# Two-layer network with pooling, bidirectional delta-rule heads and routed experts

A Trainium2 kernel in raw Bass, and a series of changes to it. Each change is traced through the code, then its result is given.

The kernel runs two layers on five engines in raw Bass, ordered by named semaphores. Layer 1 loops over eight heads; in each, PE, ACT and DVE work on a seven-level matrix inverse (ACT's loop has six levels), PE and DVE then on a recurrence over four row tiles, and at each level of its loop an engine's `beside(n)` callback slips in work, most of it for the next head. That side work shares PSUM banks 6 and 7: `SIDE` numbers each use of a bank within a head, `side6_mm` and `side7_mm` count PE's products, and `side6_read` and `side7_read` count the reads that free the bank. Convolutions run on DVE, Silu and Sqrt on ACT, the k and q squares on Pool, and SP loads weights and decay rows. Setup functions make the same side products for head 0 before the first head starts.

## The inputs

The reference program's inputs, by name, type and shape:

~~~text
x: float32 [1, 256, 1024]
c: float32 [1, 1024]
ctx: float32 [1, 256, 1024]
c_ctx: float32 [1024]
w_mod: float32 [2, 1024, 6144]
b_mod: float32 [2, 6144]
ln_g: float32 [2, 2, 1024]
ln_b: float32 [2, 2, 1024]
pool_w: float32 [1, 4, 256, 256]
pool_scale: float32 [1, 1024]
dn_w_in: float32 [1, 1024, 4128]
dn_conv: float32 [1, 5, 3072]
dn_a_log: float32 [1, 2, 8]
dn_dt_bias: float32 [1, 2, 8]
dn_norm: float32 [1, 128]
dn_w_out: float32 [1, 1024, 1024]
w_router: float32 [1024, 16]
b_router: float32 [16]
w_gate: float32 [2, 16, 1024, 256]
w_up: float32 [2, 16, 1024, 256]
w_down: float32 [2, 16, 256, 1024]
~~~

## The kernel

This version passes the check below. Parts that the changes do not touch are left out, as marked.

~~~python
import math
from contextlib import ExitStack
import concourse.bass as bass
from concourse import mybir
F32 = mybir.dt.float32
I32 = mybir.dt.int32
ALU = mybir.AluOpType
ACT = mybir.ActivationFunctionType
AXX = mybir.AxisListType.X
P = 128
D = 1024
KD = D // P
SEQ = 256
CTX = 256
GRID_W = 64
DEPTH = 2
HALF = P // 2
MT = SEQ // HALF
XT = SEQ // P
N_GROUPS = 4
PER_GROUP = 4
N_EXPERTS = N_GROUPS * PER_GROUP
FE = D // 4
FC = FE // P
WINDOWS = (2, 4, 8, 16)
NW = len(WINDOWS)
PG = D // NW
HEADS = 8
TAPS = 5
ALPHA = (2.0 * DEPTH) ** 0.25
LN_EPS = 1e-5
L2_EPS = 1e-6
BANK = 512
NCH = 6 * D // BANK
SHIFT1, SCALE1, GATE1, SHIFT2, SCALE2, GATE2 = range(6)
CONV_ROWS = TAPS * 3 * D // P
C_IDENT, C_ONES, C_UPPER, C_UPPER_IN, C_LOWER_IN, C_IOTA = 0, 1, 2, 3, 4, 5
C_NEG_F, C_NEG_B = 9, 10
C_LEVEL_F, C_LEVEL_B = 11, 18
N_CONST = 25
LEVELS = 7
def declare(nc, ctx):
# ... lines 43 to 45 left out
    def sb(name, shape, dt=F32):
        return ctx.enter_context(nc.sbuf_tensor(name, shape, dt))
# ... lines 48 to 60 left out
    m.ps = ctx.enter_context(nc.psum_tensor("banks", [P, 8, BANK], F32))
# ... lines 62 to 118 left out
def build(nc, in_x, in_c, in_ctx, in_c_ctx, in_w_mod, in_b_mod,
# ... lines 120 to 123 left out
    with ExitStack() as ctx:
# ... lines 125 to 127 left out
        def s(name):
            if name not in sems:
                sems[name] = ctx.enter_context(nc.semaphore(name))
            return sems[name]
        L0 = Layer(0, MT, tuple(range(MT)))
        L1 = Layer(1, XT, (0, 2))
        LN_BASE = {"ln0a_": 0, "ln0b_": MT, "ln1a_": 2 * MT, "ln1b_": 2 * MT + XT}
        H_BASE = {"ln0a_": 0, "ln1a_": MT}
# ... lines 136 to 138 left out
        def sp_mod(sp, i, layer, first):
            for j in range(3):
                n = 3 * (i - 4 * layer) + j
                if not first:
                    sp.wait_ge(s("mod_mm"), 3 * i + j - 2)
                sp.dma_start(v.mod_ring[j],
                             in_w_mod[layer].rearrange("(k p) n -> p k n", p=P)[:, :, bass.ds(n * BANK, BANK)]
                             ).then_inc(s(f"mod_w{j}"), 16)
                if not first:
                    sp.wait_ge(s("mod_biased"), 3 * i + j - 2)
                sp.dma_start(m.bias[:, j, :],
                             in_b_mod[layer][bass.ds(n * BANK, BANK)].partition_broadcast(P)
                             ).then_inc(s(f"mod_b{j}"), 16)
# ... lines 152 to 165 left out
        def pool_mod(pool, i, layer):
            for j in range(3):
# ... lines 168 to 170 left out
                dst = m.mod[:, bass.ds(n * BANK, BANK)]
                pool.tensor_tensor(dst, dst, m.bias[:, j, :], ALU.add).then_inc(s("mod_biased"), 1)
        def dve_norm(dve, tag, n, xt, y, y_wait, gate, mod_next, ln_wait):
            b = n % 2
# ... lines 175 to 195 left out
            ln_wait()
            dve.wait_ge(s("ln_normed"), c + 1)
            dve.tensor_tensor(tmp, tmp, m.ln[:, 0, :], ALU.mult).then_inc(s("ln_gained"), 1)
            dve.wait_ge(s("ln_gained"), c + 1)
            dve.tensor_tensor(x, tmp, m.ln[:, 1, :], ALU.add).then_inc(s("ln_x"), 1)
            if mod_next is not None:
                dve_modulate(dve, tag, n, xt, n, mod_next)
        def dve_modulate(dve, tag, n, xt, ht, which):
            c = LN_BASE[tag] + n
            dve.wait_ge(s("ln_x"), c + 1)
            h = m.h[:, ht, :]
            hc = H_BASE[tag] + n
# ... lines 208 to 211 left out
        def act_norm(act, tag, n, xt):
            b = n % 2
            c = LN_BASE[tag] + n
            act.wait_ge(s("ln_var"), c + 1)
            act.activation(v.std[:, b:b + 1], v.mean_var[:, b, 1:2], ACT.Sqrt, bias=v.eps).then_inc(s("ln_std"), 1)
            act.wait_ge(s("ln_centre"), c + 1)
            act.activation(v.tmp[:, b, :], m.x[:, xt, :], ACT.Identity, bias=v.shift_ln[:, b:b + 1],
                           scale=v.rstd[:, b:b + 1]).then_inc(s("ln_normed"), 1)
        v.eps = LN_EPS
        v.l2_eps = L2_EPS
# ... lines 222 to 230 left out
        def sp_expert(sp, L, e, half):
            srcs = (w_gate_flat, w_up_flat, w_down_flat)
            for w, dst in zip(srcs, expert_dst(half)):
                rows = D if w is not w_down_flat else FE
                base = (L.n * N_EXPERTS + e) * rows
                src = w[bass.ds(base, rows), :].rearrange("(k p) f -> p k f", p=P)
                sp.dma_start(dst, src).then_inc(s(L.tag + f"w{half}"), 16)
        def group_counts(eng, g):
            nt = eng.value_load(m.meta[0:1, bass.ds(g, 1)], min_val=1, max_val=MT)
# ... lines 240 to 253 left out
        def sp_moe_drained(sp, L):
            nt, tb = group_counts(sp, N_GROUPS - 1)
            sp.wait_ge(s(L.tag + "down"), 4 * tb + 4 * nt)
# ... lines 257 to 296 left out
        def dve_router(dve, L):
            t_ = L.tag
            T, E, G, Q = L.tiles, N_EXPERTS, N_GROUPS, PER_GROUP
# ... lines 300 to 369 left out
        def pe_moe(pe, L):
            t_ = L.tag
            T = L.tiles
# ... lines 373 to 431 left out
        def act_moe(act, L):
            t_ = L.tag
            T = L.tiles
# ... lines 435 to 456 left out
        def dve_moe(dve, L):
            t_ = L.tag
            T = L.tiles
# ... lines 460 to 531 left out
        TT = (CTX + SEQ) // P
        CT = CTX // P
        ORDER = ((0, 1, 2, 3), (1, 0, 3, 2))
        a = m.arena
        at = [0]
        def take(n, shape=None, **kw):
            r = a[:, at[0]:at[0] + n]
            at[0] += n
            return r.rearrange(shape, **kw) if shape else r
        pad = [take(2 * 260, "p (s n) -> p s n", s=2), take(2 * 260, "p (s n) -> p s n", s=2),
               take(260, "p (s n) -> p s n", s=1)]
        kT = [take(512) for _ in range(2)]
        qT = [take(256) for _ in range(2)]
        vT = take(512)
        k_rows = take(512, "p (t n) -> p t n", t=TT)
        v_rows = take(512, "p (t n) -> p t n", t=TT)
        q_square = take(256)
        square = take(256, "p (t n) -> p t n", t=XT)
        exp_q = take(512, "p (d n) -> p d n", d=2)
        qT_dec = [take(256) for _ in range(2)]
        decay = [take(512, "p (t n) -> p t n", t=TT) for _ in range(2)]
        NBT = [take(512, "p (t n) -> p t n", t=TT) for _ in range(2)]
        QK = [take(256, "p (t n) -> p t n", t=XT) for _ in range(2)]
        X = [take(512, "p (t n) -> p t n", t=TT) for _ in range(2)]
        XTr = [take(512, "p (t n) -> p t n", t=TT) for _ in range(2)]
        Pm = [take(512, "p (t n) -> p t n", t=TT) for _ in range(2)]
        state = [take(128) for _ in range(2)]
        rest = [take(128) for _ in range(2)]
        v_new = [take(128) for _ in range(2)]
        v_dec = rest
        z_silu = take(256, "p (t n) -> p t n", t=XT)
        z_gate = take(256, "p (t n) -> p t n", t=XT)
        o_rows = take(256, "p (t n) -> p t n", t=XT)
        norm_g = take(128)
        taps = take(128)
        w_ab = take(256, "p (k n) -> p k n", k=KD)
        NV = 2 * HEADS
        gc, neg_eg, beta, bdec, g_last, gate_a, total, soft = [take(64) for _ in range(8)]
        dt_b, a_neg = take(16), take(16)
        o_ss, o_rs = take(2), take(2)
        assert at[0] <= 14336, at[0]
        conv_rows = k_rows.rearrange("p t n -> p (t n)")[0:CONV_ROWS, 0:P]
        abT = exp_q.rearrange("p d n -> p (d n)")[0:2 * NV, :]
        gcT = Pm[0][0:TT * NV, 0, :]
        along = m.x[:, 1, :].rearrange("p (d t n) -> p d t n", d=2, t=TT)
        k_square, norm = m.x[:, 3, 0:BANK], m.x[:, 3, BANK:2 * BANK]
        gc_dram = nc.dram_tensor("decay_rows", (TT * NV, P), F32).ap()
# ... lines 579 to 587 left out
        DIRS = (0, 1)
        LAST = LEVELS - 1
        RP = marks([(k, st, d) for st in range(TT) for k in ("kS", "v", "S") for d in DIRS
                    if not (k == "kS" and st == 0) and not (k == "S" and st == TT - 1)])
        RD = marks([(k, st, d) for st in range(TT) for ks in (("r",), ("vd", "vn"), ("S",)) for d in DIRS for k in ks
                    if not (k == "r" and st == 0) and not (k in ("vd", "S") and st == TT - 1)
                    and not (k == "vn" and st < CT)])
        def bank(n):
            return m.ps[:, n, :]
        def bank4(n):
            return m.ps[:, n, :].rearrange("p (t n) -> p t n", t=TT)
        def P_bank(d):
            return 3 * d
        def sp_heads_first(sp):
            sp.dma_start(conv_rows, in_dn_conv[0].rearrange("j (c n) -> (j c) n", n=P)).then_inc(s("dn_small"), 16)
            sp.dma_start(w_ab, in_dn_w_in[0].rearrange("(k p) n -> p k n", p=P)[:, :, 4 * D:4 * D + 2 * NV]
                         ).then_inc(s("dn_small"), 16)
            sp.dma_start(dt_b, in_dn_dt_bias[0].rearrange("d h -> (d h)").partition_broadcast(P)).then_inc(s("dn_small"), 16)
            sp.dma_start(a_neg, in_dn_a_log[0].rearrange("d h -> (d h)").partition_broadcast(P)).then_inc(s("dn_small"), 16)
            sp.dma_start(norm_g, in_dn_norm[0].partition_broadcast(P)).then_inc(s("dn_small"), 16)
        def sp_head(sp, h, b):
            w = in_dn_w_in[0].rearrange("(k p) n -> p k n", p=P)
            for j, c in enumerate((1, 2, 0, 3)):
                sp.dma_start(head_w[b][:, j, :, :], w[:, :, bass.ds(c * D + h * P, P)]).then_inc(s(f"head_w{b}"), 16)
        SIDE = {"k_rows": (6, 0), "k+": (6, 1), "out-": (6, 2), "q+": (6, 3), "k_norm+": (6, 4), "kk+": (6, 5),
                "v_rows": (7, 0), "v+": (7, 1), "z+": (7, 2), "q_norm+": (7, 3), "qk+": (7, 4)}
        AHEAD = {"k+": 0, "v+": 0, "q+": 1, "z+": 1, "k_norm+": 2, "q_norm+": 2, "kk+": 3, "qk+": 3}
        SETUP = -1
        def side(key, h, use=None):
            b, n = SIDE[key]
            if isinstance(h, int) and h == SETUP:
                return b, AHEAD[key]
            return b, (6 if b == 6 else 5) * h + 4 + (n if use is None else use)
        def side_free(pe, key, h, use=None):
            b, n = side(key, h, use)
            if not (isinstance(n, int) and n == 0):
                pe.wait_ge(s(f"side{b}_read"), n)
        def side_made(mm, key, h):
            mm.then_inc(s(f"side{side(key, h)[0]}_mm"), 1)
        def side_wait(eng, key, h, use=None):
            b, n = side(key, h, use)
            eng.wait_ge(s(f"side{b}_mm"), n + 1)
        def side_done(ins, key, h):
            ins.then_inc(s(f"side{side(key, h)[0]}_read"), 1)
        PROJ = ("k+", "v+", "q+", "z+")
        def pe_project(pe, h, b, j):
            nxt = h + 1
            if j == 0:
                pe.wait_ge(s(f"head_w{b}"), 64 * ((nxt - b) // 2) + 64 if isinstance(h, int) else 32 * (nxt - b) + 64)
            side_free(pe, PROJ[j], h)
            w = head_w[b][:, j, :, :]
            if j < 3:
                n0 = 0 if j < 2 else CTX
                for k in range(KD):
                    mm = pe.matmul(bank(6 + j % 2)[:, 0:CTX + SEQ - n0], w[:, k, :], m.hT[:, k, n0:CTX + SEQ],
                                   start=(k == 0), stop=(k == KD - 1))
            else:
                for t in range(XT):
                    for k in range(KD):
                        mm = pe.matmul(bank(7)[:, t * P:(t + 1) * P], m.hT[:, k, CTX + t * P:CTX + (t + 1) * P],
                                       w[:, k, :], start=(k == 0), stop=(k == KD - 1))
            side_made(mm, PROJ[j], h)
        def act_project(act, h, j):
            side_wait(act, PROJ[j], h)
            ahead = isinstance(h, int) and h == SETUP
            if j < 3:
                if not ahead:
                    act.wait_ge(s("conv_step"), 3 * TAPS * h + TAPS * (j + 1))
                n = 2 if j < 2 else 1
                side_done(act.copy(pad[j][:, :, 2:2 + SEQ], bank(6 + j % 2)[:, 0:n * SEQ].rearrange(
                    "p (s n) -> p s n", s=n)), PROJ[j], h)
            else:
                if not ahead:
                    act.wait_ge(s("z_gate"), h + 1)
                side_done(act.activation(z_silu, bank(7)[:, 0:SEQ].rearrange("p (t n) -> p t n", t=XT), ACT.Silu),
                          PROJ[j], h)
        def conv_out(j, b):
            return (kT[b], vT, qT[b])[j]
        def dve_conv(dve, h, b, j):
            bk, n_side = side(PROJ[j], h)
            dve.wait_ge(s(f"side{bk}_read"), n_side + 1)
            if j == 1 and not (isinstance(h, int) and h == SETUP):
                bk, n_side = side("v_rows", h)
                dve.wait_ge(s(f"side{bk}_read"), n_side + 1)
            n = 2 if j < 2 else 1
            out = conv_out(j, b).rearrange("p (s n) -> p s n", s=n)
            chunk = (HEADS, 2 * HEADS, 0)[j] + 1
            for c in range(TAPS):
                tap = taps[:, bass.ds(h + (c * 3 * HEADS + chunk), 1)]
                src = pad[j][:, :, c:c + SEQ]
                if c == 0:
                    ins = dve.tensor_scalar(out, src, tap, None, ALU.mult)
                else:
                    dve.wait_ge(s("conv_step"), 3 * TAPS * (h + 1) + TAPS * j + c)
                    ins = dve.scalar_tensor_tensor(out=out, in0=src, scalar=tap, in1=out, op0=ALU.mult, op1=ALU.add)
                ins.then_inc(s("conv_step"), 1)
        def act_conv(act, h, b, j):
            act.wait_ge(s("conv_step"), 3 * TAPS * (h + 1) + TAPS * (j + 1))
            act.activation(conv_out(j, b), conv_out(j, b), ACT.Silu).then_inc(s("conv_silu"), 1)
        def pool_square(pool, h, b, j, first=False):
            pool.wait_ge(s("conv_silu"), 3 * (h + 1) + (1, 0, 3)[j])
            if not (isinstance(h, int) and h == SETUP):
                side_wait(pool, ("k_norm+", None, "q_norm+")[j], SETUP if first else h - 1)
            src, dst = ((kT[b], k_square), None, (qT[b], q_square))[j]
            pool.tensor_tensor(dst, src, src, ALU.mult).then_inc(s("squares"), 1)
        def pe_norm(pe, h, j):
            key = ("k_norm+", None, "q_norm+")[j]
            side_free(pe, key, h)
            pe.wait_ge(s("squares"), 2 * (h + 1) + 1 + j // 2)
            src, n = ((k_square, 512), None, (q_square, 256))[j]
            side_made(pe.matmul(bank(6 + j // 2)[:, 0:n], v.ones, src, start=True, stop=True), key, h)
        def act_norm_root(act, h, j):
            key = ("k_norm+", None, "q_norm+")[j]
            side_wait(act, key, h)
            if j == 2:
                act.wait_ge(s("k_normed"), h + 2)
            elif not (isinstance(h, int) and h == SETUP):
                act.wait_ge(s("q_normed"), h + 1)
            n = 512 if j == 0 else 256
            side_done(act.activation(norm[:, 0:n], bank(6 + j // 2)[:, 0:n], ACT.Sqrt, bias=v.l2_eps), key, h)
        def dve_normed(dve, h, b, j):
            key = ("k_norm+", None, "q_norm+")[j]
            bk, n_side = side(key, h)
            dve.wait_ge(s(f"side{bk}_read"), n_side + 1)
            n = 512 if j == 0 else 256
            r = norm[:, 0:n]
            dve.reciprocal(r, r).then_inc(s("norm_step"), 1)
            dve.wait_ge(s("norm_step"), 2 * (h + 1) + 1 + j // 2)
            if j == 0:
                dve.tensor_tensor(kT[b], kT[b], r, ALU.mult).then_inc(s("k_normed"), 1)
            else:
                dve.scalar_tensor_tensor(out=qT[b], in0=r, scalar=float(P) ** -0.5, in1=qT[b], op0=ALU.mult,
                                         op1=ALU.mult).then_inc(s("q_normed"), 1)
        def sp_along(sp, h):
            if not (isinstance(h, int) and h == SETUP):
                sp.wait_ge(s("decay_exp"), 2 * (h + 1))
                sp.wait_ge(s("exp_q"), h + 1)
            rows = gc_dram.rearrange("(t d h) n -> h d t n", t=TT, d=2)[bass.ds(h + 1, 1)]
            for d in DIRS:
                sp.dma_start(along[:, d], rows[0, d].partition_broadcast(P)).then_inc(s("along"), 16)
        def dve_decay(dve, h):
            dve.wait_ge(s("along"), 32 * (h + 1) + 32)
            for d in DIRS:
                neg = m.const[:, (C_NEG_F + d) * P:(C_NEG_F + d + 1) * P].unsqueeze(1).to_broadcast([P, TT, P])
                dve.tensor_tensor(decay[d], along[:, d], neg, ALU.add).then_inc(s("decay_step"), 1)
            for d in DIRS:
                dve.wait_ge(s("decay_step"), 2 * (h + 1) + d + 1)
                dve.tensor_tensor(decay[d], decay[d], vecs(gc, d, h + 1), ALU.subtract).then_inc(s("decay_exp"), 1)
        def act_decay(act, h):
            act.wait_ge(s("along"), 32 * (h + 1) + 32)
            if not (isinstance(h, int) and h == SETUP):
                act.wait_ge(s("q_dec"), 2 * (h + 1))
            act.activation(exp_q.rearrange("p d (t n) -> p d t n", t=XT), along[:, :, CT:TT, :], ACT.Exp
                           ).then_inc(s("exp_q"), 1)
            for d in DIRS:
                act.wait_ge(s("decay_exp"), 2 * (h + 1) + d + 1)
                act.activation(decay[d], decay[d], ACT.Exp).then_inc(s("decay"), 1)
        def pe_products(pe, h, b, j):
            if j == 0:
                side_free(pe, "kk+", h)
                pe.wait_ge(s("k_normed"), h + 2)
                for t in range(TT):
                    mm = pe.matmul(bank(6)[:, t * P:(t + 1) * P], kT[b][:, t * P:(t + 1) * P],
                                   kT[b][:, t * P:(t + 1) * P], start=True, stop=True)
                side_made(mm, "kk+", h)
            else:
                side_free(pe, "qk+", h)
                pe.wait_ge(s("q_normed"), h + 2)
                for t in range(XT):
                    mm = pe.matmul(bank(7)[:, t * P:(t + 1) * P], kT[b][:, (CT + t) * P:(CT + t + 1) * P],
                                   qT[b][:, t * P:(t + 1) * P], start=True, stop=True)
                side_made(mm, "qk+", h)
        def dve_nbt(dve, h, d):
            side_wait(dve, "kk+", h)
            dve.wait_ge(s("decay"), 2 * (h + 1) + d + 1)
            ins = dve.tensor_tensor(NBT[d], decay[d], bank4(6), ALU.mult)
            if d == 0:
                ins.then_inc(s("nbt_step"), 1)
                dve.wait_ge(s("nbt_step"), h + 2)
            else:
                side_done(ins, "kk+", h)
                bk, n_side = side("kk+", h)
                dve.wait_ge(s(f"side{bk}_read"), n_side + 1)
            dve.tensor_tensor(NBT[d], NBT[d], vecs(beta, d, h + 1), ALU.mult).then_inc(s("nbt"), 1)
        def dve_queries(dve, h, b, first):
            side_wait(dve, "qk+", SETUP if first else h - 1)
            if not first:
                dve.wait_ge(s("o_done"), h)
# ... lines 776 to 791 left out
        def act_rows(act, h, j):
            key = ("k_rows", "v_rows")[j]
            side_wait(act, key, h)
            side_done(act.copy((k_rows, v_rows)[j], bank4(6 + j)), key, h)
# ... lines 796 to 802 left out
        def pe_inverse(pe, h, fill):
            def turn(n, d):
                pe.wait_ge(s("inv_x"), 2 * LEVELS * h + 2 * n + d + 1)
                for t in range(TT):
                    mm = pe.transpose(bank(P_bank(d) + 2)[:, t * P:(t + 1) * P], X[d][:, t, :], v.ident)
                mm.then_inc(s("inv_turned"), 1)
            for n in range(LEVELS):
                for d in DIRS:
                    if n == 0:
                        pe.wait_ge(s("nbt"), 2 * h + d + 1)
                    else:
                        pe.wait_ge(s("inv_x"), 2 * LEVELS * h + 2 * n + d - 1)
                    for t in range(TT):
                        out = bank(P_bank(d))[:, t * P:(t + 1) * P]
                        if n == 0:
                            mm = pe.transpose(out, NBT[d][:, t, :], v.ident)
                        else:
                            mm = pe.matmul(out, NBT[d][:, t, :], X[d][:, t, :], start=True, stop=True)
                    mm.then_inc(s("inv_p"), 1)
                    if n >= 1:
                        turn(n - 1, d)
                fill(n)
                if n == 0:
                    continue
                for d in DIRS:
                    pe.wait_ge(s("inv_pm"), 2 * LEVELS * h + 2 * n + d + 1)
                    pe.wait_ge(s("inv_xt"), 2 * LAST * h + 2 * n + d - 1)
                    l, r, out = (XTr[d], Pm[d], P_bank(d) + 1) if n < LAST else (Pm[d], XTr[d], P_bank(d) + 2)
                    for t in range(TT):
                        mm = pe.matmul(bank(out)[:, t * P:(t + 1) * P], l[:, t, :], r[:, t, :], start=True, stop=True)
                    mm.then_inc(s("inv_xp"), 1)
        def act_inverse(act, h, fill):
            for n in range(LAST):
                for d in DIRS:
                    act.wait_ge(s("inv_turned"), 2 * LAST * h + 2 * n + d + 1)
                    act.copy(XTr[d], bank4(P_bank(d) + 2)).then_inc(s("inv_xt"), 1)
                fill(n)
# ... lines 840 to 856 left out
        def pe_recur(pe, h, b, fill):
            rd = lambda key: pe.wait_ge(s("rec_done"), len(RD) * h + RD[key])
            pe.wait_ge(s("inv_x"), 2 * LEVELS * (h + 1))
            bk, n = side("v_rows", h)
            pe.wait_ge(s(f"side{bk}_read"), n + 1)
            for st in range(TT):
# ... lines 863 to 872 left out
                for d in DIRS:
# ... lines 874 to 876 left out
                    pe.matmul(bank(2 * d + 1)[:, 0:P], XTr[d][:, t, :], rest[d] if st else v_rows[:, t, :],
                              start=True, stop=True).then_inc(s("rec_mm"), 1)
                for d in DIRS:
                    t = ORDER[d][st]
# ... lines 881 to 891 left out
        def dve_recur(dve, h, fill):
            rp = lambda key: dve.wait_ge(s("rec_mm"), len(RP) * h + RP[key])
            own = lambda key: dve.wait_ge(s("rec_done"), len(RD) * h + RD[key])
            done = lambda ins: ins.then_inc(s("rec_done"), 1)
            for st in range(TT):
                for d in DIRS:
# ... lines 898 to 920 left out
        def act_output_rows(act, h):
            act.wait_ge(s("o_done"), h + 1)
            act.copy(o_rows, m.ps[:, 4:6, 0:P]).then_inc(s("o_rows"), 1)
        def act_output_std(act, h):
            act.wait_ge(s("o_squares"), h + 1)
            act.activation(o_ss, o_ss, ACT.Sqrt, bias=v.l2_eps, scale=1.0 / P).then_inc(s("o_std"), 1)
        def dve_output_squares(dve, h):
            dve.wait_ge(s("o_rows"), h + 1)
            dve.tensor_tensor(square, o_rows, o_rows, ALU.mult).then_inc(s("o_step"), 1)
            dve.wait_ge(s("o_step"), 3 * h + 1)
            dve.tensor_reduce(o_ss, square, AXX, ALU.add).then_inc(s("o_squares"), 1)
        def dve_output(dve, h):
            dve.wait_ge(s("o_std"), h + 1)
            dve.reciprocal(o_rs, o_ss).then_inc(s("o_step"), 1)
            dve.wait_ge(s("o_step"), 3 * h + 2)
            dve.tensor_tensor(o_rows, o_rows, o_rs.unsqueeze(2).to_broadcast([P, XT, P]), ALU.mult
                              ).then_inc(s("o_step"), 1)
            dve.wait_ge(s("o_step"), 3 * h + 3)
            dve.wait_ge(s("z_gate"), h + 1)
            dve.tensor_tensor(o_rows, o_rows, z_gate, ALU.mult).then_inc(s("o_gated"), 1)
        def pe_output(pe, h, use=None):
            side_free(pe, "out-", h, use)
            pe.wait_ge(s("o_gated"), h)
            for t in range(XT):
                mm = pe.transpose(bank(6)[:, t * P:(t + 1) * P], o_rows[:, t, :], v.ident)
            side_made(mm, "out-", h)
        def act_output(act, h, use=None):
            side_wait(act, "out-", h, use)
            side_done(act.copy(oT[:, bass.ds(h - 1, 1), :].rearrange("p a n -> p (a n)"), bank(6)[:, 0:SEQ]),
                      "out-", h)
        def pe_head(pe, h, b, first=False, last=False):
            def beside(n):
                if n == 0:
                    pe_rows(pe, h, b, 0)
                if n == 1:
                    pe_rows(pe, h, b, 1)
                if n == 2 and last:
                    pe_output(pe, h, 1)
                if last:
                    return
                if n in (1, 2, 3, 5):
                    pe_project(pe, h, 1 - b, (1, 2, 3, 5).index(n))
                if n == 2:
                    if first:
                        pe.sem_inc(s("side6_mm"), 1)
                    else:
                        pe_output(pe, h)
                if n == 4:
                    pe_norm(pe, h, 0)
                if n == 6:
                    pe_norm(pe, h, 2)
            if not first:
                pe.wait_ge(s("o_rows"), h)
            pe_inverse(pe, h, beside)
            pe_recur(pe, h, b, lambda st: pe_products(pe, h, 1 - b, st) if st < 2 and not last else None)
            if last:
                pe_output(pe, h + 1, 2 - 6)
        def act_head(act, h, b, first=False, last=False):
            act_rows(act, h, 0)
            def beside(n):
                if n == 0:
                    act_rows(act, h, 1)
                    if not first:
                        act_output_std(act, h - 1)
                if n == 1 and last:
                    act_output(act, h, 1)
                if last:
                    return
                if n < 2:
                    act_project(act, h, n)
                if n == 1:
                    if first:
                        act.wait_ge(s("side6_mm"), side("out-", h)[1] + 1)
                        act.sem_inc(s("side6_read"), 1)
                    else:
                        act_output(act, h)
                if n == 2:
                    act_conv(act, h, 1 - b, 0)
                    act_project(act, h, 2)
                if n == 3:
                    act_conv(act, h, 1 - b, 1)
                    act_decay(act, h)
                if n == 4:
                    act_conv(act, h, 1 - b, 2)
                    act_norm_root(act, h, 0)
                if n == 5:
                    act_project(act, h, 3)
                    act_norm_root(act, h, 2)
            act_inverse(act, h, beside)
            act_output_rows(act, h)
            if last:
                act_output_std(act, h)
                act_output(act, h + 1, 2 - 6)
        def dve_head(dve, h, b, first=False, last=False):
            def beside(n):
                if n == 0:
                    dve_queries(dve, h, b, first)
                    if not first:
                        dve_output_squares(dve, h - 1)
                if n == 1 and not first:
                    dve_output(dve, h - 1)
                if last:
                    return
                if n in (2, 3, 4):
                    dve_conv(dve, h, 1 - b, n - 2)
                if n == 2:
                    dve_decay(dve, h)
                if n in (5, 6):
                    dve_normed(dve, h, 1 - b, 2 * (n - 5))
            dve_inverse(dve, h, beside)
            dve_recur(dve, h, lambda st: dve_nbt(dve, h, st - 2) if st >= 2 and not last else None)
            if last:
                dve_output_squares(dve, h)
                dve_output(dve, h)
        def pool_head(pool, h, b, first=False, last=False):
            pool_gate(pool, h, first)
            if not last:
# ... lines 1038 to 1045 left out
        def pe_dn_setup(pe):
            for n in range(2 * MT):
# ... lines 1048 to 1052 left out
                for k in range(4):
                    mm = pe.transpose(m.ps[:, 6 + n % 2, k * P:(k + 1) * P],
                                      m.h[:, t, (4 * half + k) * P:(4 * half + k + 1) * P], v.ident)
                mm.then_inc(s("dn_turned"), 1)
            pe.wait_ge(s("dn_hT"), 4 * MT)
            pe.wait_ge(s("dn_small"), 16 * 5)
# ... lines 1059 to 1061 left out
            mm.then_inc(s("abT_mm"), 1)
            pe.wait_ge(s("abT"), 1)
            for t in range(TT):
                mm = pe.transpose(bank(4)[:, t * 2 * NV:(t + 1) * 2 * NV], abT[:, t * P:(t + 1) * P],
                                  v.ident[0:2 * NV, 0:2 * NV])
            mm.then_inc(s("ab_rows"), 1)
            for j in range(4):
                pe_project(pe, SETUP, 0, j)
            pe.wait_ge(s("log_decay"), 1)
            W = TT * NV
            pe.matmul(bank(3)[:, 0:W], v.upper_in, gate_a, start=True, stop=True)
            pe.matmul(bank(3)[:, W:2 * W], v.lower_in, gate_a, start=True, stop=True)
            pe.matmul(bank(3)[:, 2 * W:3 * W], v.ones, gate_a, start=True, stop=True).then_inc(s("cumulated"), 1)
            pe.wait_ge(s("cum_rows"), 1)
            pe.wait_ge(s("taps"), 1)
            pe.transpose(bank(5)[0:W, 0:P], gc, v.ident).then_inc(s("gc_turned"), 1)
            for j in (0, 2):
                pe_norm(pe, SETUP, j)
            for j in range(2):
                pe_products(pe, SETUP, 0, j)
        def act_dn_setup(act):
            for n in range(2 * MT):
                t, half = divmod(n, 2)
                act.wait_ge(s("dn_turned"), n + 1)
                src = m.ps[:, 6 + n % 2, :].rearrange("p (k n) -> p k n", k=4)
                for seg, c in ((CTX, 0), (0, HALF)):
                    act.copy(m.hT[:, 4 * half:4 * half + 4, seg + t * HALF:seg + (t + 1) * HALF], src[:, :, c:c + HALF]
                             ).then_inc(s("dn_hT"), 1)
            act.wait_ge(s("taps_turned"), 1)
            act.copy(taps[:, 0:CONV_ROWS], bank(5)[:, 0:CONV_ROWS]).then_inc(s("taps"), 1)
            act.wait_ge(s("abT_mm"), 1)
            act.copy(abT, m.ps[0:2 * NV, 3, :]).then_inc(s("abT"), 1)
            for j in range(4):
                act_project(act, SETUP, j)
            ab = bank(4)[:, 0:TT * 2 * NV].rearrange("p (t c) -> p t c", t=TT)
            act.wait_ge(s("gate_a"), 1)
            act.activation(beta.rearrange("p (t c) -> p t c", t=TT), ab[:, :, NV:2 * NV], ACT.Sigmoid
                           ).then_inc(s("beta"), 1)
            act.activation(soft, gate_a, ACT.Abs).then_inc(s("soft_step"), 1)
            act.wait_ge(s("soft_step"), 1)
            act.activation(soft, soft, ACT.Exp, scale=-1.0).then_inc(s("soft_step"), 1)
            act.wait_ge(s("soft_step"), 2)
            act.activation(soft, soft, ACT.Ln, bias=1.0).then_inc(s("soft_step"), 1)
            act.activation(a_neg, a_neg, ACT.Exp).then_inc(s("soft_step"), 1)
            act.wait_ge(s("gc_turned"), 1)
            act.copy(gcT, bank(5)[0:TT * NV, 0:P]).then_inc(s("gcT"), 1)
            act.activation(neg_eg, gc, ACT.Exp).then_inc(s("exps"), 1)
            act.activation(g_last, total, ACT.Exp).then_inc(s("exps"), 1)
            act.activation(bdec, bdec, ACT.Exp).then_inc(s("exps"), 1)
            for j in range(3):
                act_conv(act, SETUP, 0, j)
            for j in (0, 2):
                act_norm_root(act, SETUP, j)
            act_decay(act, SETUP)
        def dve_dn_setup(dve):
            for j in range(3):
                dve.memset(pad[j], 0.0).then_inc(s("pads"), 1)
# ... lines 1119 to 1127 left out
            dve.tensor_tensor(g3, ab[:, :, 0:NV], dt_b.unsqueeze(1).to_broadcast([P, TT, NV]), ALU.add
                              ).then_inc(s("gate_a"), 1)
            dve.wait_ge(s("soft_step"), 4)
            then(dve.scalar_tensor_tensor(out=gate_a, in0=gate_a, scalar=0.0, in1=soft, op0=ALU.max, op1=ALU.add))
# ... lines 1132 to 1134 left out
            W = TT * NV
# ... lines 1136 to 1139 left out
            then(dve.tensor_copy(total, bank(3)[:, 2 * W:3 * W]))
            dve.tensor_tensor(bdec, total, gc, ALU.subtract).then_inc(s("cum_rows"), 1)
            dve.wait_ge(s("exps"), 3)
            dve.wait_ge(s("beta"), 1)
            then(dve.tensor_scalar(neg_eg, neg_eg, -1.0, None, ALU.mult))
            then(dve.tensor_tensor(bdec, bdec, beta, ALU.mult))
            dve.wait_ge(s("taps"), 1)
            for j in range(3):
                dve_conv(dve, SETUP, 0, j)
            for j in (0, 2):
                dve_normed(dve, SETUP, 0, j)
            dve_decay(dve, SETUP)
            for d in DIRS:
                dve_nbt(dve, SETUP, d)
        def pe_dn_out(pe):
            pe.wait_ge(s("w_out"), 32)
            pe.wait_ge(s("side6_read"), 6 * (HEADS - 1) + 4 + 3)
            for t in range(XT):
                for half in range(2):
                    for h in range(HEADS):
                        mm = pe.matmul(bank(2 * t + half), oT[:, h, t * P:(t + 1) * P],
                                       w_out[h // 4][:, h % 4, half * BANK:(half + 1) * BANK],
                                       start=(h == 0), stop=(h == HEADS - 1))
                mm.then_inc(s("dn_y"), 1)
# ... lines 1164 to 1169 left out
        def _(sp):
            sp_mod(sp, 0, 0, True)
            with sp.Fori(1, 4) as i:
                sp_mod(sp, i, 0, False)
            sp.wait_ge(s("mod_mm"), NCH)
            sp_moe(sp, L0)
            sp_moe_drained(sp, L0)
            for i in range(4, 8):
                sp_mod(sp, i, 1, False)
            sp.wait_ge(s("ln_normed"), 2 * MT)
            sp.wait_ge(s("mod_mm"), 2 * NCH)
            sp_heads_first(sp)
            for b in range(2):
                sp_head(sp, b, b)
            sp.dma_start(w_out[1], in_dn_w_out[0][4 * P:8 * P, :].rearrange("(h p) n -> p h n", p=P)).then_inc(s("w_out"), 16)
            sp.wait_ge(s("in1_h"), MT)
            for t in range(XT):
                sp.dma_start(m.x[HALF:P, 2 * t, :], m.x[0:HALF, 2 * t + 1, :]).then_inc(s("x_moved"), 16)
            sp.wait_ge(s("dn_turned"), 2 * MT)
            sp.dma_start(w_out[0], in_dn_w_out[0][0:4 * P, :].rearrange("(h p) n -> p h n", p=P)).then_inc(s("w_out"), 16)
            sp.wait_ge(s("gcT"), 1)
            sp.dma_start(gc_dram, gcT).then_inc(s("gc_rows"), 16)
            sp.wait_ge(s("gc_rows"), 16)
            sp.wait_ge(s("x_moved"), 32)
            sp_along(sp, SETUP)
            sp_along(sp, 0)
            with sp.Fori(1, HEADS // 2) as i:
                for b in range(2):
                    sp.wait_ge(s("side7_mm"), 10 * i + 5 * b - 8)
                    sp_head(sp, 2 * i + b, b)
                    sp_along(sp, 2 * i + b - 1)
            sp.wait_ge(s("dn_y"), XT)
            sp_moe(sp, L1)
            for n, t in enumerate(L1.x_tiles):
                sp.wait_ge(s("ln_x"), 2 * MT + XT + n + 1)
                sp.dma_start(out_dram[0, n * P:(n + 1) * P, :], m.x[:, t, :]).then_inc(s("stored"), 16)
            sp.wait_ge(s("stored"), 16 * XT)
# ... lines 1207 to 1219 left out
        def _(act):
# ... lines 1221 to 1238 left out
            with act.Fori(2, 4) as i:
                act_mod(act, i, 0)
            act.wait_ge(s("ln_x"), MT)
            ln_loads(act, 0, 1)
            act_router(act, L0)
            act_moe(act, L0)
            act_mod(act, 4, 1)
            for t in range(MT):
                act_norm(act, "ln0b_", t, t)
            act_mod(act, 5, 1)
            act_mod(act, 6, 1)
            act.wait_ge(s("ln_x"), 2 * MT)
            ln_loads(act, 1, 0)
            act_mod(act, 7, 1)
            act.wait_ge(s("pads"), 3)
            act_dn_setup(act)
            heads(act, act_head)
            for t in range(XT):
                act_norm(act, "ln1a_", t, L1.x_tiles[t])
            act.wait_ge(s("ln_x"), 2 * MT + XT)
            ln_loads(act, 1, 1)
            act_router(act, L1)
# ... lines 1261 to 1264 left out
        def _(pe):
# ... lines 1266 to 1274 left out
                pe_mod(pe, i, both, False)
            pe_router(pe, L0)
            pe.wait_ge(s("mod_copied"), NCH)
            pe_moe(pe, L0)
            nt, tb = group_counts(pe, N_GROUPS - 1)
            pe.wait_ge(s(L0.tag + "summed"), 4 * tb + 4 * nt + 1)
            for i in range(4, 8):
                pe_mod(pe, i, lambda i, j: v.c_mix if 3 * (i - 4) + j < 4 else v.c_lat, False)
            pe_dn_setup(pe)
            heads(pe, pe_head)
            pe_dn_out(pe)
            pe_router(pe, L1)
            pe_moe(pe, L1)
        @block.vector
        def _(dve):
            dve.wait_ge(s("c_turned"), 1)
            cT = m.ps[:, 7, 0:2 * KD]
            lat = cT[:, 0:KD].unsqueeze(2).to_broadcast([P, KD, HALF])
            ctx_c = cT[:, KD:2 * KD].unsqueeze(2).to_broadcast([P, KD, HALF])
            dve.tensor_copy(v.c_mix[:, :, 0:HALF], lat).then_inc(s("c_spread"), 1)
            dve.tensor_copy(v.c_mix[:, :, HALF:P], ctx_c).then_inc(s("c_spread"), 1)
            dve.tensor_copy(v.c_lat, cT[:, 0:KD].unsqueeze(2).to_broadcast([P, KD, P])).then_inc(s("c_spread"), 1)
            def first_h(tag, biased):
                dve.wait_ge(s("mod_biased"), biased)
# ... lines 1299 to 1311 left out
            for t in range(MT):
                dve_norm(dve, "ln0a_", t, t, pool_y, lambda n: dve.wait_ge(s("pool_y"), n + 1), mod_vec(GATE1),
                         None, lambda: dve.wait_ge(s("ln_vec"), 32))
            dve.wait_ge(s("mod_biased"), 10)
            for t in range(MT):
                dve_modulate(dve, "ln0a_", t, t, t, (SHIFT2, SCALE2))
            dve_router(dve, L0)
            dve_moe(dve, L0)
            dve.wait_ge(s("mod_biased"), NCH)
            dve.wait_ge(s("moe0_y_added"), 2)
            for t in range(MT):
                dve_norm(dve, "ln0b_", t, t, lambda n: v.y_rows[:, n, :], lambda n: None, mod_vec(GATE2),
                         None, lambda: dve.wait_ge(s("ln_vec"), 64))
            dve.wait_ge(s("ln_x"), 2 * MT)
            first_h("in1_", NCH + 4)
            dve_dn_setup(dve)
            heads(dve, dve_head)
            dve.wait_ge(s("mod_biased"), 2 * NCH)
            dve.wait_ge(s("x_moved"), 32)
            for t in range(XT):
                dve_norm(dve, "ln1a_", t, L1.x_tiles[t], dn_y, lambda n: dve.wait_ge(s("dn_y"), n + 1), mod_vec(GATE1),
                         None, lambda: dve.wait_ge(s("ln_vec"), 96))
            dve.wait_ge(s("dn_y"), XT)
            for t in range(XT):
# ... lines 1336 to 1339 left out
            for t in range(XT):
                dve_norm(dve, "ln1b_", t, L1.x_tiles[t], lambda n: v.y_rows[:, n, :], lambda n: None, mod_vec(GATE2),
                         None, lambda: dve.wait_ge(s("ln_vec"), 128))
def constants():
    import numpy as np
    i, j = np.arange(P)[:, None], np.arange(P)[None, :]
    c = np.zeros((P, N_CONST * P), np.float32)
    def put(at, value):
        c[:, at * P:at * P + value.shape[1]] = value
    put(C_IDENT, i == j)
# ... lines 1350 to 1353 left out
    put(C_IOTA, np.tile(np.arange(1, MT * P + 1), (P, 1)))
# ... lines 1355 to 1380 left out
_INS = ["x", "c", "ctx", "c_ctx", "w_mod", "b_mod", "ln_g", "ln_b", "pool_w", "pool_scale", "dn_w_in", "dn_conv",
        "dn_a_log", "dn_dt_bias", "dn_norm", "dn_w_out", "w_router", "b_router", "w_gate", "w_up", "w_down"]
def kernel(**inputs):
# ... lines 1384 to 1390 left out
    for name, a in given:
        a = _np.ascontiguousarray(a)
        arrays[f"in_{name}_dram"] = a
        args.append(nc.dram_tensor(f"in_{name}_dram", a.shape, F32, kind="ExternalInput").ap())
    args.append(nc.dram_tensor("out_dram", (1, SEQ, D), F32, kind="ExternalOutput").ap())
# ... lines 1396 to 1398 left out
~~~

## The check

Each version is built for the chip and then run in the instruction-level simulator with its race detector on. The run must end, and the outputs must be finite and agree with the reference within bounds. A version can fail by a data race (a PSUM bank conflict among them), a semaphore race, a deadlock, NaN or inf, wrong values, a read of memory that it has not written, or a refusal by the build. The simulator fills memory that was never written with NaN and refuses most reads of bytes that still belong to an earlier tile.

## Change 1, to the kernel above

~~~diff
--- before.py
+++ after.py
@@ -609,15 +609,18 @@
             w = in_dn_w_in[0].rearrange("(k p) n -> p k n", p=P)
             for j, c in enumerate((1, 2, 0, 3)):
                 sp.dma_start(head_w[b][:, j, :, :], w[:, :, bass.ds(c * D + h * P, P)]).then_inc(s(f"head_w{b}"), 16)
-        SIDE = {"k_rows": (6, 0), "k+": (6, 1), "out-": (6, 2), "q+": (6, 3), "k_norm+": (6, 4), "kk+": (6, 5),
-                "v_rows": (7, 0), "v+": (7, 1), "z+": (7, 2), "q_norm+": (7, 3), "qk+": (7, 4)}
-        AHEAD = {"k+": 0, "v+": 0, "q+": 1, "z+": 1, "k_norm+": 2, "q_norm+": 2, "kk+": 3, "qk+": 3}
+        SIDE = {"k_rows": (6, 0), "k+": (6, 1), "out-": (6, 2), "q+": (6, 3), "k_norm+": (6, 4),
+                "q_norm+": (6, 5), "kk+": (6, 6), "v_rows": (7, 0), "v+": (7, 1), "z+": (7, 2), "qk+": (7, 3)}
+        SIDE6, SIDE7 = 7, 4
+        AHEAD6, AHEAD7 = 5, 3
+        AHEAD = {"k+": 0, "v+": 0, "q+": 1, "z+": 1, "k_norm+": 2, "q_norm+": 3, "kk+": 4, "qk+": 2}
         SETUP = -1
         def side(key, h, use=None):
             b, n = SIDE[key]
             if isinstance(h, int) and h == SETUP:
                 return b, AHEAD[key]
-            return b, (6 if b == 6 else 5) * h + 4 + (n if use is None else use)
+            per, ahead = (SIDE6, AHEAD6) if b == 6 else (SIDE7, AHEAD7)
+            return b, per * h + ahead + (n if use is None else use)
         def side_free(pe, key, h, use=None):
             b, n = side(key, h, use)
             if not (isinstance(n, int) and n == 0):
@@ -695,7 +698,7 @@
             side_free(pe, key, h)
             pe.wait_ge(s("squares"), 2 * (h + 1) + 1 + j // 2)
             src, n = ((k_square, 512), None, (q_square, 256))[j]
-            side_made(pe.matmul(bank(6 + j // 2)[:, 0:n], v.ones, src, start=True, stop=True), key, h)
+            side_made(pe.matmul(bank(6)[:, 0:n], v.ones, src, start=True, stop=True), key, h)
         def act_norm_root(act, h, j):
             key = ("k_norm+", None, "q_norm+")[j]
             side_wait(act, key, h)
@@ -704,7 +707,7 @@
             elif not (isinstance(h, int) and h == SETUP):
                 act.wait_ge(s("q_normed"), h + 1)
             n = 512 if j == 0 else 256
-            side_done(act.activation(norm[:, 0:n], bank(6 + j // 2)[:, 0:n], ACT.Sqrt, bias=v.l2_eps), key, h)
+            side_done(act.activation(norm[:, 0:n], bank(6)[:, 0:n], ACT.Sqrt, bias=v.l2_eps), key, h)
         def dve_normed(dve, h, b, j):
             key = ("k_norm+", None, "q_norm+")[j]
             bk, n_side = side(key, h)
@@ -960,6 +963,8 @@
                     return
                 if n in (1, 2, 3, 5):
                     pe_project(pe, h, 1 - b, (1, 2, 3, 5).index(n))
+                if n == 5:
+                    pe_norm(pe, h, 2)
                 if n == 2:
                     if first:
                         pe.sem_inc(s("side6_mm"), 1)
@@ -967,14 +972,12 @@
                         pe_output(pe, h)
                 if n == 4:
                     pe_norm(pe, h, 0)
-                if n == 6:
-                    pe_norm(pe, h, 2)
             if not first:
                 pe.wait_ge(s("o_rows"), h)
             pe_inverse(pe, h, beside)
             pe_recur(pe, h, b, lambda st: pe_products(pe, h, 1 - b, st) if st < 2 and not last else None)
             if last:
-                pe_output(pe, h + 1, 2 - 6)
+                pe_output(pe, h + 1, 2 - SIDE6)
         def act_head(act, h, b, first=False, last=False):
             act_rows(act, h, 0)
             def beside(n):
@@ -989,44 +992,44 @@
                 if n < 2:
                     act_project(act, h, n)
                 if n == 1:
+                    act_conv(act, h, 1 - b, 0)
                     if first:
                         act.wait_ge(s("side6_mm"), side("out-", h)[1] + 1)
                         act.sem_inc(s("side6_read"), 1)
                     else:
                         act_output(act, h)
                 if n == 2:
-                    act_conv(act, h, 1 - b, 0)
                     act_project(act, h, 2)
-                if n == 3:
                     act_conv(act, h, 1 - b, 1)
                     act_decay(act, h)
-                if n == 4:
+                if n == 3:
                     act_conv(act, h, 1 - b, 2)
                     act_norm_root(act, h, 0)
+                if n == 4:
+                    act_norm_root(act, h, 2)
                 if n == 5:
                     act_project(act, h, 3)
-                    act_norm_root(act, h, 2)
             act_inverse(act, h, beside)
             act_output_rows(act, h)
             if last:
                 act_output_std(act, h)
-                act_output(act, h + 1, 2 - 6)
+                act_output(act, h + 1, 2 - SIDE6)
         def dve_head(dve, h, b, first=False, last=False):
             def beside(n):
                 if n == 0:
                     dve_queries(dve, h, b, first)
                     if not first:
                         dve_output_squares(dve, h - 1)
+                if n in (1, 2, 3) and not last:
+                    dve_conv(dve, h, 1 - b, n - 1)
                 if n == 1 and not first:
                     dve_output(dve, h - 1)
                 if last:
                     return
-                if n in (2, 3, 4):
-                    dve_conv(dve, h, 1 - b, n - 2)
-                if n == 2:
+                if n == 1:
                     dve_decay(dve, h)
-                if n in (5, 6):
-                    dve_normed(dve, h, 1 - b, 2 * (n - 5))
+                if n in (4, 5):
+                    dve_normed(dve, h, 1 - b, 2 * (n - 4))
             dve_inverse(dve, h, beside)
             dve_recur(dve, h, lambda st: dve_nbt(dve, h, st - 2) if st >= 2 and not last else None)
             if last:
@@ -1153,7 +1156,7 @@
                 dve_nbt(dve, SETUP, d)
         def pe_dn_out(pe):
             pe.wait_ge(s("w_out"), 32)
-            pe.wait_ge(s("side6_read"), 6 * (HEADS - 1) + 4 + 3)
+            pe.wait_ge(s("side6_read"), SIDE6 * (HEADS - 1) + AHEAD6 + 3)
             for t in range(XT):
                 for half in range(2):
                     for h in range(HEADS):
@@ -1195,7 +1198,7 @@
             sp_along(sp, 0)
             with sp.Fori(1, HEADS // 2) as i:
                 for b in range(2):
-                    sp.wait_ge(s("side7_mm"), 10 * i + 5 * b - 8)
+                    sp.wait_ge(s("side7_mm"), SIDE7 * (2 * i + b - 3) + AHEAD7 + 3)
                     sp_head(sp, 2 * i + b, b)
                     sp_along(sp, 2 * i + b - 1)
             sp.wait_ge(s("dn_y"), XT)
~~~

The change moves q_norm+ to bank 6, renumbers the side counts, and runs convolutions and norms earlier, with act_conv and dve_conv ahead of act_output and dve_output. Two things are to be checked: whether SIDE, AHEAD and the per-head totals match the order in which banks 6 and 7 are written and read, and whether the waits of PE, ACT, DVE and Pool form no cycle in the new order.

PE writes bank 6 in the order k_rows (n == 0), k+ (1), out- (2), q+ (3), k_norm+ (4), q_norm+ (5), kk+ (`pe_recur`): seven uses, numbered 0 to 6. Bank 7 gets v_rows, v+, z+, qk+: four. Setup makes five and three, which are `AHEAD6` and `AHEAD7`. `pe_norm` and `act_norm_root` both name `bank(6)`. The last output is use 7 * 8 + 5 - 5 = 56, and `pe_dn_out` waits for 57. SP's first z+ wait inside a head is 4 * 0 + 3 + 3 = 6, head 0's z+.

PE's n == 5 norm needs `side6_read` 10 and `squares` 4; Pool's square needs `conv_silu` 6. Both come from ACT's n == 3, which needs PE's n == 4 and DVE's n == 3. ACT's n == 4 Sqrt needs PE's n == 5 and DVE's n == 4; DVE's n == 5 needs that Sqrt.

In the kernel, DVE's n == 6 norm already needed ACT's n == 5, hence `inv_x` 12: level n - 1's X precedes DVE's `beside(n)`, so every wait points back. `act.sem_inc` follows `act_conv`'s wait for `conv_step` 20, so DVE's wait for `side6_read` 7 has passed before 8 is written.

Verdict: it passes the check.

Result: the version passed the check.

## Change 2, on top of change 1

~~~diff
--- before.py
+++ after.py
@@ -538,6 +538,12 @@
             r = a[:, at[0]:at[0] + n]
             at[0] += n
             return r.rearrange(shape, **kw) if shape else r
+        norm_g = take(128)
+        taps = take(128)
+        w_ab = take(256, "p (k n) -> p k n", k=KD)
+        NV = 2 * HEADS
+        gc, neg_eg, beta, bdec, g_last, gate_a, total, soft = [take(64) for _ in range(8)]
+        dt_b, a_neg = take(16), take(16)
         pad = [take(2 * 260, "p (s n) -> p s n", s=2), take(2 * 260, "p (s n) -> p s n", s=2),
                take(260, "p (s n) -> p s n", s=1)]
         kT = [take(512) for _ in range(2)]
@@ -552,7 +558,6 @@
         decay = [take(512, "p (t n) -> p t n", t=TT) for _ in range(2)]
         NBT = [take(512, "p (t n) -> p t n", t=TT) for _ in range(2)]
         QK = [take(256, "p (t n) -> p t n", t=XT) for _ in range(2)]
-        X = [take(512, "p (t n) -> p t n", t=TT) for _ in range(2)]
         XTr = [take(512, "p (t n) -> p t n", t=TT) for _ in range(2)]
         Pm = [take(512, "p (t n) -> p t n", t=TT) for _ in range(2)]
         state = [take(128) for _ in range(2)]
@@ -562,13 +567,9 @@
         z_silu = take(256, "p (t n) -> p t n", t=XT)
         z_gate = take(256, "p (t n) -> p t n", t=XT)
         o_rows = take(256, "p (t n) -> p t n", t=XT)
-        norm_g = take(128)
-        taps = take(128)
-        w_ab = take(256, "p (k n) -> p k n", k=KD)
-        NV = 2 * HEADS
-        gc, neg_eg, beta, bdec, g_last, gate_a, total, soft = [take(64) for _ in range(8)]
-        dt_b, a_neg = take(16), take(16)
         o_ss, o_rs = take(2), take(2)
+        assert at[0] <= 13312, at[0]
+        X = [take(512, "p (t n) -> p t n", t=TT) for _ in range(2)]
         assert at[0] <= 14336, at[0]
         conv_rows = k_rows.rearrange("p t n -> p (t n)")[0:CONV_ROWS, 0:P]
         abT = exp_q.rearrange("p d n -> p (d n)")[0:2 * NV, :]
@@ -598,7 +599,7 @@
             return m.ps[:, n, :].rearrange("p (t n) -> p t n", t=TT)
         def P_bank(d):
             return 3 * d
-        def sp_heads_first(sp):
+        def sp_dn_small(sp):
             sp.dma_start(conv_rows, in_dn_conv[0].rearrange("j (c n) -> (j c) n", n=P)).then_inc(s("dn_small"), 16)
             sp.dma_start(w_ab, in_dn_w_in[0].rearrange("(k p) n -> p k n", p=P)[:, :, 4 * D:4 * D + 2 * NV]
                          ).then_inc(s("dn_small"), 16)
@@ -1068,8 +1069,7 @@
                 mm = pe.transpose(bank(4)[:, t * 2 * NV:(t + 1) * 2 * NV], abT[:, t * P:(t + 1) * P],
                                   v.ident[0:2 * NV, 0:2 * NV])
             mm.then_inc(s("ab_rows"), 1)
-            for j in range(4):
-                pe_project(pe, SETUP, 0, j)
+        def pe_dn_cumulate(pe):
             pe.wait_ge(s("log_decay"), 1)
             W = TT * NV
             pe.matmul(bank(3)[:, 0:W], v.upper_in, gate_a, start=True, stop=True)
@@ -1078,6 +1078,9 @@
             pe.wait_ge(s("cum_rows"), 1)
             pe.wait_ge(s("taps"), 1)
             pe.transpose(bank(5)[0:W, 0:P], gc, v.ident).then_inc(s("gc_turned"), 1)
+        def pe_dn_first(pe):
+            for j in range(4):
+                pe_project(pe, SETUP, 0, j)
             for j in (0, 2):
                 pe_norm(pe, SETUP, j)
             for j in range(2):
@@ -1094,8 +1097,6 @@
             act.copy(taps[:, 0:CONV_ROWS], bank(5)[:, 0:CONV_ROWS]).then_inc(s("taps"), 1)
             act.wait_ge(s("abT_mm"), 1)
             act.copy(abT, m.ps[0:2 * NV, 3, :]).then_inc(s("abT"), 1)
-            for j in range(4):
-                act_project(act, SETUP, j)
             ab = bank(4)[:, 0:TT * 2 * NV].rearrange("p (t c) -> p t c", t=TT)
             act.wait_ge(s("gate_a"), 1)
             act.activation(beta.rearrange("p (t c) -> p t c", t=TT), ab[:, :, NV:2 * NV], ACT.Sigmoid
@@ -1106,12 +1107,16 @@
             act.wait_ge(s("soft_step"), 2)
             act.activation(soft, soft, ACT.Ln, bias=1.0).then_inc(s("soft_step"), 1)
             act.activation(a_neg, a_neg, ACT.Exp).then_inc(s("soft_step"), 1)
+        def act_dn_exps(act):
             act.wait_ge(s("gc_turned"), 1)
             act.copy(gcT, bank(5)[0:TT * NV, 0:P]).then_inc(s("gcT"), 1)
             act.activation(neg_eg, gc, ACT.Exp).then_inc(s("exps"), 1)
             act.activation(g_last, total, ACT.Exp).then_inc(s("exps"), 1)
             act.activation(bdec, bdec, ACT.Exp).then_inc(s("exps"), 1)
+        def act_dn_first(act):
+            act_project(act, SETUP, 0)
             for j in range(3):
+                act_project(act, SETUP, j + 1)
                 act_conv(act, SETUP, 0, j)
             for j in (0, 2):
                 act_norm_root(act, SETUP, j)
@@ -1177,19 +1182,15 @@
             sp.wait_ge(s("mod_mm"), NCH)
             sp_moe(sp, L0)
             sp_moe_drained(sp, L0)
-            for i in range(4, 8):
+            for i in (4, 5):
                 sp_mod(sp, i, 1, False)
-            sp.wait_ge(s("ln_normed"), 2 * MT)
-            sp.wait_ge(s("mod_mm"), 2 * NCH)
-            sp_heads_first(sp)
-            for b in range(2):
-                sp_head(sp, b, b)
-            sp.dma_start(w_out[1], in_dn_w_out[0][4 * P:8 * P, :].rearrange("(h p) n -> p h n", p=P)).then_inc(s("w_out"), 16)
+            sp.wait_ge(s("ln_x"), 2 * MT)
+            sp_dn_small(sp)
+            for i in (6, 7):
+                sp_mod(sp, i, 1, False)
             sp.wait_ge(s("in1_h"), MT)
             for t in range(XT):
                 sp.dma_start(m.x[HALF:P, 2 * t, :], m.x[0:HALF, 2 * t + 1, :]).then_inc(s("x_moved"), 16)
-            sp.wait_ge(s("dn_turned"), 2 * MT)
-            sp.dma_start(w_out[0], in_dn_w_out[0][0:4 * P, :].rearrange("(h p) n -> p h n", p=P)).then_inc(s("w_out"), 16)
             sp.wait_ge(s("gcT"), 1)
             sp.dma_start(gc_dram, gcT).then_inc(s("gc_rows"), 16)
             sp.wait_ge(s("gc_rows"), 16)
@@ -1198,7 +1199,7 @@
             sp_along(sp, 0)
             with sp.Fori(1, HEADS // 2) as i:
                 for b in range(2):
-                    sp.wait_ge(s("side7_mm"), SIDE7 * (2 * i + b - 3) + AHEAD7 + 3)
+                    sp.wait_ge(s("side7_mm"), 10 * i + 5 * b - 8)
                     sp_head(sp, 2 * i + b, b)
                     sp_along(sp, 2 * i + b - 1)
             sp.wait_ge(s("dn_y"), XT)
~~~

The change reorders the arena, splits the setup functions on PE and ACT, moves the small loads earlier, drops several SP loads and rewrites the side7_mm wait. Two things are to be checked: whether pe_dn_cumulate, pe_dn_first, act_dn_exps and act_dn_first are called so that cumulated, gcT and exps advance, and whether head_w and w_out receive every load their semaphore waits count on.

The PE block calls `pe_dn_setup(pe)` and then `heads(pe, pe_head)`; the ACT block calls `act_dn_setup(act)` and then `heads(act, act_head)`. The diff ends the first at the `ab_rows` increment and the second at the Exp of `a_neg`. The rest moves into `pe_dn_cumulate`, `pe_dn_first`, `act_dn_exps` and `act_dn_first`. These names are new, so no unchanged line calls them, and the diff adds no call. `cumulated`, `gcT` and `exps` therefore stay at 0.

DVE must pass `dve.wait_ge(s("exps"), 3)` before `dve_nbt(dve, SETUP, d)`, so `nbt` stays at 0. PE enters head 0 and waits in level 0 for `nbt` 2 * 0 + 0 + 1 = 1. ACT enters `act_rows` and waits for `side6_mm` 7 * 0 + 5 + 0 + 1 = 6; setup's five products were never issued and k_rows lies behind PE's `nbt` wait. SP waits for `gcT` 1.

The loads are a second fault: `sp_head(sp, b, b)` and both `w_out` loads are gone, while `pe_project` wants 64 on `head_w1` and `pe_dn_out` wants 32 on `w_out`. PE comes to those waits only after `nbt`, so the missing setup calls stop the engines first, in a deadlock.

Verdict: it deadlocks.

Result: the version deadlocked.

~~~text
DeadlockException: Deadlock detected!
simulate(): machine quiescent with 48 timeline(s) still parked — deadlock:
  core 0 I-1152: parked on SemWait { wait: SyncWait { sync_type: semaphore, id: 136, ant_name: Some("side6_mm"), wait_mode: sem_ge_imm, wait_value: Some(6), wait_reg: None }, receive_overhead_ns: 8 }
  core 0 I-1154: parked on DeviceAcquire { device: Engine { engine: Activation, component: WAIT_STAGE }, role: OTHER, parts: DeviceParts { mask: 65535, mode: 0 } }
  core 0 I-1156: parked on DeviceAcquire { device: Engine { engine: Activation, component: WAIT_STAGE }, role: OTHER, parts: DeviceParts { mask: 65535, mode: 0 } }
  core 0 I-1158: parked on DeviceAcquire { device: Engine { engine: Activation, component: WAIT_STAGE }, role: OTHER, parts: DeviceParts { mask: 65535, mode: 0 } }
[cut]
~~~

## Change 3, on top of change 1

~~~diff
--- before.py
+++ after.py
@@ -698,7 +698,7 @@
             side_free(pe, key, h)
             pe.wait_ge(s("squares"), 2 * (h + 1) + 1 + j // 2)
             src, n = ((k_square, 512), None, (q_square, 256))[j]
-            side_made(pe.matmul(bank(6)[:, 0:n], v.ones, src, start=True, stop=True), key, h)
+            side_made(pe.matmul(bank(6 + j // 2)[:, 0:n], v.ones, src, start=True, stop=True), key, h)
         def act_norm_root(act, h, j):
             key = ("k_norm+", None, "q_norm+")[j]
             side_wait(act, key, h)
@@ -707,7 +707,7 @@
             elif not (isinstance(h, int) and h == SETUP):
                 act.wait_ge(s("q_normed"), h + 1)
             n = 512 if j == 0 else 256
-            side_done(act.activation(norm[:, 0:n], bank(6)[:, 0:n], ACT.Sqrt, bias=v.l2_eps), key, h)
+            side_done(act.activation(norm[:, 0:n], bank(6 + j // 2)[:, 0:n], ACT.Sqrt, bias=v.l2_eps), key, h)
         def dve_normed(dve, h, b, j):
             key = ("k_norm+", None, "q_norm+")[j]
             bk, n_side = side(key, h)
~~~

The change puts the q norm's matmul and its Sqrt read back on bank 7, while the q_norm+ counts stay on the side6 semaphores. Two things are to be checked: whether act_project has read z+ from bank 7 into z_silu before pe_norm writes there, and whether qk+ is written to bank 7 only after act_norm_root has read the q norm.

At n == 5 PE issues `pe_project` for z+, which fills `bank(7)` columns 0 to 255 in two tiles of 128, and then `pe_norm(pe, h, 2)`. With j = 2 the norm's matmul now goes to `bank(7)[:, 0:256]`, the same columns, with `start=True`. Its `side_free` asks only for `side6_read` 7 * 0 + 5 + 5 = 10 in head 0, the k norm's Sqrt; the z+ read counts on `side7_read`, for which it does not wait.

ACT reads the q norm in `beside(4)`, after waiting for `side6_mm` 11, and reads z+ in `beside(5)`. So the norm's product is in the bank before ACT's Silu starts. Its wait, `side7_mm` 6, was already met by the overwritten z+, and `z_silu` receives Silu of q's summed squares. The accesses are ordered through `side6_mm`, in the wrong order.

qk+ waits for `side7_read` 6, given by that Silu. The Trainium skill's PSUM page calls ScalarE's queue strict FIFO, and the Sqrt precedes the Silu there; `q_normed` 2 also follows the Sqrt. That place holds. In setup ACT reads z+ before its norms, so head 0's gate is right and heads 1 to 7 are gated by false values.

Verdict: it gives wrong values.

Result: the version gave wrong values.

~~~text
output 0 (1, 256, 1024): relative error 1.210e+00 (under 2e-2 is asked for); farthest at (0, 59, 90): -6.796579360961914 for 5.4182257652282715
~~~
